# A change to a kernel

A Trainium2 kernel in raw Bass. Each change is traced through the code before it is run; then its result is given, and at the end why.

## The inputs

From the reference program:

~~~python
D_MODEL = 1024
BATCH = 1
SEQ = 512
DEPTH = 1
MEM_LEN = 256
EPS = 1e-6
S5_WIDTH = 512
S5_GROUP = 16
S5_GROUPS = S5_WIDTH // S5_GROUP
S5_STATE = 64
SGU_WIDTH = 1024
SGU_HEADS = 8
SGU_HEAD_DIM = SGU_WIDTH // SGU_HEADS
CHUNK = 128
XATTN_HEADS = 4
XATTN_HEAD_DIM = D_MODEL // XATTN_HEADS
D_FF = ((8 * D_MODEL // 3 + 255) // 256) * 256
OFF_U = S5_WIDTH
OFF_V = OFF_U + SGU_WIDTH
OFF_GA = OFF_V + SGU_WIDTH
OFF_GB = OFF_GA + D_MODEL
IN_COLS = OFF_GB + D_MODEL
DEPTH_2 = 2
HEAD_DIM = 64
BLOCK = 128
ROPE_THETA = 10000.0
FOX_HEADS = 8
DSA_HEADS = 8
IDX_HEADS = 4
IDX_DIM = 64
DSA_TOPK_MAX = 256
RET_HEADS = 8
SWA_Q_HEADS = 8
SWA_KV_HEADS = 2
SWA_WINDOW = 128
N_BRANCH = 4
BRANCH_WIDTH = 8 * HEAD_DIM
D_FF_2 = 2816
CONV_WIDTH = 3
N_IN = sum(COL_SIZES)
_drawn_inputs = setup_inputs
def setup_inputs(seed=0):
    out = dict(first_inputs(seed))
    for name, value in second_inputs(seed + 1).items():
        if name != "x":
            out[name + "_2"] = value
    return out
def setup_inputs(seed=0):
    import zlib
    import numpy as np
    out = dict(_drawn_inputs(seed))
    spreads = {}
    factors = {'s5_lam_re': 64.0,
     'sgu_ln_g': 6.073,
     'sgu_ln_b': 6.312,
     'sgu_bias': 3.577,
     'xattn_norm_g': 8.0,
     'mem_norm_g': 6.455,
     'forget_bias_2': 31.544,
     'ret_norm_2': 5.306,
     'attn_sinks_2': 59.47,
     'conv_b_2': 4.88,
     'final_norm_2': 7.737,
     'ffn_norm_g': 6.608,
     'ffn_norm_2': 3.678}
    for name, (base, spread) in spreads.items():
        noise = np.random.default_rng([zlib.crc32(name.encode()), seed]).standard_normal(out[name].shape)
        drawn = base * np.exp(spread * noise) if base else spread * noise
        out[name] = __import__('jax').numpy.asarray(drawn.astype(out[name].dtype))
    for name, factor in factors.items():
        out[name] = (out[name] * factor).astype(out[name].dtype)
    return out
~~~

## The kernel

This version passes the check below. Parts that the changes do not touch are left out, as marked.

~~~python
from contextlib import ExitStack
import numpy as np
import concourse.bass as bass
from concourse import mybir
ALU = mybir.AluOpType
ACT = mybir.ActivationFunctionType
F32 = mybir.dt.float32
F32R = mybir.dt.float32r
AXX = mybir.AxisListType.X
P = 128
T = 512
NB = T // P
D = 1024
KD = D // P
# ... lines 15 to 19 left out
H = 8
HD = 64
# ... lines 22 to 37 left out
MF, MW, MVB, MVD, MIX2 = 0, 8, 12, 76, 204
SLOTS = 8
ARENA = 27776
SPLITS = 4
# ... lines 42 to 55 left out
PRIMED = 1
class Ring:
    def __init__(self):
        self.slot, self.split, self.before, self.landed, self.units = {}, {}, {}, {}, {}
        self.room, self.split_room = {}, {}
        at = before = 0
        pieces, owner, split_owner = [0] * SLOTS, [0] * SLOTS, [0] * SPLITS
        stages = [("a", 0, pad_units(FIRST))] + [("b", l, pad_units(LAYER)) for l in range(LAYERS)]
        for stage, l, parts in stages:
            for part in parts:
                reps, body = (part[1], part[2]) if part[0] == "loop" else (1, part)
# ... lines 67 to 94 left out
              "xo0", "xo1", "ss_ff", (5, ["upa", "upb"]), "upc", "dn0", "dn1", "ss_fin"]
JOBS_LAYER = ["vecs", "ss_at", "mix1", "mix2", "ix1", "ix2", "ix3", "qB", "qA", "kA", "lf", "vA",
              "ft", "fb0", "fb1", "tA", "tB", "qC", "kC", "vC", "qD", "gC", "tC", "tD",
# ... lines 98 to 103 stand in the diff
        seq, count = 0, [0, 0]
        for stage, l, jobs in [("a", 0, JOBS_FIRST)] + [("b", l, JOBS_LAYER) for l in range(LAYERS)] + [
                ("c", 0, JOBS_LAST)]:
            for job in jobs:
                reps, body = job if isinstance(job, tuple) else (1, [job])
                for i in range(reps):
# ... lines 110 to 115 left out
    def nth(self, name, l=0, i=0):
        v = self.before[(name, 0, 0)]
        for reg, other in ((l, (1, 0)), (i, (0, 1))):
            if (name,) + other in self.before:
                v = v + reg * (self.before[(name,) + other] - self.before[(name, 0, 0)])
        return v
# ... lines 122 to 160 left out
W_AT, W_FF, W_RET, W_CB, W_C2, W_C0, W_C1 = 0, 8, 16, 20, 64, 108, 152
W_ROWS1, W_ROWS2 = 108, 88
def two_blocks(nc, I, out):
    ring, jobs = Ring(), Jobs()
    ds = bass.ds
    with ExitStack() as ctx:
        def sb(name, *shape):
            return ctx.enter_context(nc.sbuf_tensor(name, [P, *shape], F32))
# ... lines 169 to 172 left out
        S = Signals()
# ... lines 174 to 176 left out
        drained = [S["half0_drained"], S["half1_drained"]]
        ps = [ctx.enter_context(nc.psum_tensor(f"half{h}", [P, 4 * T], F32)) for h in range(2)]
# ... lines 179 to 185 left out
        C, at = {}, 0
# ... lines 187 to 191 left out
        vec = sb("vec", W_ROWS1 + W_ROWS2)
        vec0 = sb("vec0", V_ROWS)
        rms = sb("rms", T)
        qz = sb("qz", 2, T)
# ... lines 196 to 209 left out
        def banks(h, n=4, w=T):
            return ps[h][:, 0:n * T].rearrange("p (a b) -> p a b", b=T)[:, :, 0:w]
# ... lines 212 to 243 left out
        Q, K, V = A(0, NB, T), A(2048, NB, T), A(4096, NB, T)
        qB, gC, qD = A(6144, NB, T), K, Q
        mix1, mix2 = A(8192, NB, T), A(10240, NB, MIX2)
        kBB, kII, kDD = A(11056, T), A(11568, T), A(4096, 2, T)
        selb = A(12080, 1280)
        logit = A(13360, 2, 1280)
        probT = A(15920, 1280)
        fb, part = A(17200, H, T), A(17200, NB, T)
        otm = A(21296, NB, T)
        yAH, yAL, yBH, yBL = R(23344, NB, T), R(25392, NB, T), R(6144, NB, T), R(11056, NB, T)
        yCH, yCL, yDH, yDL = R(19248, NB, T), R(2048, NB, T), R(0, NB, T), R(4096, NB, T)
# ... lines 255 to 265 left out
        causal = [(0, 0, 128, 896, 0), (1, 0, 256, 1024, 128), (2, 0, 384, 512, 384), (3, 0, 512, 0, 768)]
        window = [(0, 0, 128, 896, 0), (1, 0, 256, 1024, 128), (2, 128, 256, 512, 384), (3, 256, 256, 0, 640)]
        forward = [(0, 512, 0, 0), (1, 384, 512, 512), (2, 256, 1024, 896), (3, 128, 896, 1152)]
        def turned_blocks(blocks):
            return [(j, b, k0, at) for j in range(NB) for b, k0, n, _, at in blocks if k0 <= j * P < k0 + n]
        def nth_head(br, l):
            return l * (4 * H) + ("fox", "dsa", "ret", "swa").index(br) * H
        def nth_soft(br, l):
            return l * (3 * H) + ("fox", "dsa", "swa").index(br) * H
        def done(eng, name, l=0, i=0):
            eng.wait_ge(weights_used, ring.at(ring.before, name, ring.units[name] - 1, l, i) + 1)
        def plain(eng):
            eng.nop(nofuse=True)
        def read_out(eng, name, l=0, i=0):
            eng.wait_ge(drained[jobs.half[name]], jobs.nth(name, l, i) + 1)
        for name, reps, after in (("aupa", 5, "aupc"), ("bupa", 5, "bupc")):
            for u in range(ring.units[name]):
                assert ring.slot[(name, u)] == ring.slot[(after, u)] and ring.split_room[(name, u)] == ring.split_room[(after, u)]
                for table in (ring.before, ring.landed):
                    assert ring.at(table, name, u, 0, reps) == ring.at(table, after, u, 0, 0)
        def lin(w, r0, c0):
            return lambda u: [(slice(0, 512), w[ds(r0 + u * P, P), ds(c0, 512)])]
        block = ctx.enter_context(nc.Block())
        @block.sync
        def _(sp):
            sp.dma_start(x_in, I["x"].rearrange("(b p) d -> p b d", p=P)).then_inc(S["x_loaded"], 16)
            def load(name, pieces, l=0, i=0):
                for u in range(ring.units[name]):
# ... lines 294 to 298 left out
                    for cols, src in pieces(u):
                        sp.dma_start(slot[:, s, cols], src).then_inc(landed[s], 16)
# ... lines 301 to 327 left out
            with sp.Fori(0, LAYERS) as l:
                r = l * D
                sp.wait_ge(S["vecs_turned"], 1)
                sp.wait_ge(S["merged_b"], PRIMED + l * 6)
                seen = S["layer_vecs_loaded"]
                for at, n, key in ((W_AT, 8, "attn_norm_2"), (W_FF, 8, "ffn_norm_2"), (W_RET, 4, "ret_norm_2"), (W_CB, 44, "conv_b_2")):
                    sp.dma_start(vrow[at:at + n, 0, :], I[key][ds(l, 1), :].rearrange("o (r p) -> (o r) p", p=P)).then_inc(seen, 16)
                taps = I["conv_w_2"]
                sp.dma_start(vrow[W_C2:W_C2 + 44, 0, :], taps[ds(l * 3 + 2, 1), :].rearrange("o (r p) -> (o r) p", p=P)).then_inc(seen, 16)
                sp.dma_start(vrow[0:88, 1, :], taps[ds(l * 3, 2), :].rearrange("o (r p) -> (o r) p", p=P)).then_inc(seen, 16)
                sp.dma_start(sink[:, :], I["attn_sinks_2"][ds(l, 1), :].to_broadcast([P, H])).then_inc(seen, 16)
                sp.dma_start(fbias[0:H, :], I["forget_bias_2"][ds(l, 1), :].rearrange("o h -> h o")).then_inc(seen, 16)
                def cols(*pieces):
# ... lines 341 to 374 left out
        def _(pe):
            def fill(name, l=0, i=0):
                h, n = jobs.half[name], jobs.nth(name, l, i)
                if not isinstance(n, int) or n > 0:
                    pe.wait_ge(drained[h], n)
                return ps[h]
            def linear(name, act, l=0, i=0, n=T, tokens=None, cols=512, ready=None):
                o = fill(name, l, i)
                last = ring.units[name] - 1
                for k in range(last + 1):
# ... lines 385 to 388 left out
                    high, rest = act(k)
# ... lines 390 to 422 left out
            pe.sem_inc(S["s5_out"], PRIMED)
# ... lines 424 to 463 left out
            with pe.Fori(0, 2) as c:
# ... lines 465 to 475 left out
                def out_of_states(t):
                    e, d, j = t // 8, t % 8 // 4, t % 4
                    pe.wait_ge(S["s5_back_dve"], c * 16 + t + 1)
                    pe.wait_ge(S["s5_back_pool"], PRIMED + c * 16 + t + 1)
                    if t % 8 == 0:
                        pe.wait_ge(S["s5_y_read"], PRIMED + c * 2)
# ... lines 482 to 494 left out
            pe.wait_ge(S["s5_y_read"], PRIMED + 4)
# ... lines 496 to 578 left out
            with pe.Fori(0, LAYERS) as l:
# ... lines 580 to 587 left out
                pe.wait_ge(S["roped"], PRIMED + l * 5 + 1)
# ... lines 589 to 607 left out
                for b in range(NB):
                    if b == 0:
                        plain(pe)
# ... lines 611 to 613 left out
                for g in range(2):
                    o = fill(f"bfb{g}", l)
                    for h in range(4):
                        for n, part_of_sum in enumerate((fFH, fFL)):
# ... lines 618 to 632 stand in the diff
                    def head(i, p, last):
# ... lines 634 to 640 stand in the diff
                            scores(i + 1, p)
                        pe.wait_ge(S["heads_turned_read"], nth_soft(br, l) + h + 1)
                        pe.wait_ge(S["heads_out_read"], PRIMED + nth_head(br, l) + h)
# ... lines 644 to 654 stand in the diff
                    head(3, 0, True)
                    head(3, 1, True)
                    pe.wait_ge(S["heads_out_read"], PRIMED + nth_head(br, l) + H)
                def turn_out(name):
                    o = fill(name, l)
                    for c in range(NB):
                        for b in range(NB):
# ... lines 662 to 671 stand in the diff
                linear("bvC", stream, l, tokens=NB)
                for name in ("bqD", "bgC"):
                    pe.wait_ge(drained[jobs.half[name]], jobs.nth(name, l))
                pe.wait_ge(S["roped"], PRIMED + l * 5 + 4)
                read_out(pe, "bvC", l)
                def ret_scores(i, p):
                    h = i * 2 + p
                    pe.wait_ge(S["heads_staged"], nth_head("ret", l) + h + 1)
                    pe.wait_ge(S["heads_scores_read"], PRIMED + nth_head("ret", l) + h)
                    for j, n, at, _ in forward:
                        mm = pe.matmul(ps[0][:, at:at + n], qz[:, p, j * P:j * P + P],
                                       Q[:, ds(i, 1), j * P:T].rearrange("p a b -> p (a b)"), start=True, stop=True)
                    mm.then_inc(S["heads_scores"], 1)
                def ret_out(i, p):
                    h = i * 2 + p
                    pe.wait_ge(S["heads_scores_read"], PRIMED + nth_head("ret", l) + h + 1)
                    pe.wait_ge(S["heads_out_read"], PRIMED + nth_head("ret", l) + h)
# ... lines 689 to 700 left out
                ret_scores(3, 1)
                ret_out(3, 0)
                ret_out(3, 1)
# ... lines 704 to 714 stand in the diff
                        linear(f"bgt{n}", stream, l, c)
                        if n == 2:
                            pe.wait_ge(S["yc_split"], l + 1)
                        linear(f"bbr{n}", split(high, rest), l, c)
                linear("bwo0", halves(merged_bH, merged_bL), l, ready=lambda k: (S[f"merged_b_split{k // 4}"], l + 1))
                linear("bwo1", halves(merged_bH, merged_bL), l)
                square_sum("bss_ff", l)
                with pe.Fori(0, 5) as i:
                    linear("bupa", stream, l, i, ready=normed("bss_ff", l))
# ... lines 724 to 736 left out
        def _(act):
# ... lines 738 to 748 left out
            def evac(dst, src, h, func=ACT.Copy, **kw):
                act.activation(dst, src, func, **kw).then_inc(drained[h], 1)
            def round_units(name, l, i, units, cols):
                for u in units:
                    s, p = ring.slot[(name, u)], ring.split[(name, u)]
                    act.wait_ge(landed[s], ring.at(ring.landed, name, u, l, i))
                    free = ring.at(ring.before, name, u, l, i) + ring.split_room[(name, u)]
                    if not isinstance(free, int) or free > 0:
                        act.wait_ge(weights_used, free)
                    act.activation(wH[:, p, 0:cols], slot[:, s, 0:cols], ACT.Copy).then_inc(weights_high, 1)
            def ahead(name, l=0, i=0, cols=512):
                round_units(name, l, i, range(SPLITS), cols)
            def others(name, l=0, i=0, cols=512):
                round_units(name, l, i, range(SPLITS, ring.units[name]), cols)
            def square_first(name, src):
                act.activation(squares(name), src, ACT.Square).then_inc(S["squared_first"], 1)
# ... lines 765 to 774 left out
            def round_norm(name, l=0):
                for k in range(KD):
                    act.wait_ge(S["normed_chunk"], split_chunks(name, l) + k + 1)
                    act.activation(nH[:, k, :], squares(name)[:, k, :], ACT.Copy).then_inc(S["normed_high"], 1)
# ... lines 779 to 798 left out
            R = [row[0:32, n, :] for n in range(24)]
# ... lines 800 to 806 left out
            act.activation(R[13], R[11], ACT.Sin, bias=half_pi[0:32, :], scale=-TWO_PI).then_inc(S["s5_circle"], 1)
# ... lines 808 to 829 left out
            with act.Fori(0, 2) as c:
                act.wait_ge(S["s5_out"], PRIMED + c * 16)
# ... lines 832 to 837 left out
                def turns(t):
# ... lines 839 to 841 left out
                    act.activation(whole[:, t % 2, :], rms[:, :], ACT.Identity, scale=rate, bias=rounder).then_inc(S["s5_turns"], 1)
                turns(0)
                turns(1)
                for t in range(16):
# ... lines 846 to 848 left out
                    if t >= 3:
                        act.wait_ge(S["s5_back_dve"], c * 16 + t - 2)
                        act.wait_ge(S["s5_back_pool"], PRIMED + c * 16 + t - 2)
# ... lines 852 to 858 left out
            act.wait_ge(S["s5_y_read"], PRIMED + 4)
            act.activation(uT, uT, ACT.Gelu_apprx_tanh).then_inc(S["s5_gelu"], 1)
            act.wait_ge(S["s5_gelu"], 1)
            act.activation(yH, uT, ACT.Copy).then_inc(S["ya_high"], 1)
# ... lines 863 to 867 left out
            act.activation(yH, uT, ACT.Copy).then_inc(S["ya_high"], 1)
# ... lines 869 to 884 left out
            act.activation(mH, mT, ACT.Copy).then_inc(S["mem_high"], 1)
# ... lines 886 to 890 left out
            with act.Fori(0, 2) as c:
# ... lines 892 to 894 left out
                for n, (key, then) in enumerate((("ga", "gb"), ("gb", None))):
                    done(act, "a" + key, 0, c)
                    act.wait_ge(drained[jobs.half["apa"]], jobs.nth("apa", 0, c) + (n - 1))
# ... lines 898 to 904 left out
            def round_merged(c, ready, merged, high, signal):
                act.wait_ge(*ready)
                act.activation(high[c], merged[:, 4 * c:4 * c + 4, :], ACT.Copy).then_inc(signal, 1)
# ... lines 908 to 942 left out
            def x_exp(h):
                act.wait_ge(S["x_max"], h + 1)
                p, half = h % 2, jobs.half[f"axs{h}"]
                for b in range(NB):
                    ins = act.activation(xp[:, p, b, :], ps[half][:, b * M:b * M + M], ACT.Exp, scale=float((D // 4) ** -0.5),
                                         bias=stat[:, 64 + 4 * p + b:65 + 4 * p + b], accum_out=stat[:, 72 + 4 * p + b:73 + 4 * p + b])
                ins.then_inc(drained[half], 1)
# ... lines 950 to 952 left out
            def x_outs(h):
                act.wait_ge(S["x_out"], h + 1)
                act.activation(xoH[:, 2 * h:2 * h + 2, :], banks(jobs.half[f"axv{h}"], n=2), ACT.Copy).then_inc(S["xo_high"], 1)
# ... lines 956 to 974 left out
            def round_ff(raw, g):
                act.activation(ffH[:, ds(g * 2, 2), :], raw, ACT.Copy).then_inc(S["ff_high"], 1)
# ... lines 977 to 979 left out
            def silu_a(name, p, i=0):
                done(act, name, 0, i)
                act.activation(sg_a[:, p, :, :], banks(jobs.half[name], n=2), ACT.Silu).then_inc(S["silu_a"], 1)
# ... lines 983 to 1004 left out
            with act.Fori(0, LAYERS) as l:
# ... lines 1006 to 1009 left out
                ahead("bmix1", l)
                root("bss_at", l)
                round_norm("bss_at", l)
                def rope_read(name, dst, turn_no):
                    done(act, name, l)
                    act.wait_ge(S["roped"], PRIMED + l * 5 + turn_no)
                    h = jobs.half[name]
                    act.activation(dst, banks(h), ACT.Copy)
                    for r in range(0, P, 32):
                        ins = act.activation(part[r:r + 32, :, :], banks(h)[r ^ 32:(r ^ 32) + 32, :, :], ACT.Copy)
# ... lines 1020 to 1027 stand in the diff
                evac(mix2, banks(h, w=MIX2), h)
                act.wait_ge(S["roped"], PRIMED + l * 5 + 1)
                for r in (0, HD):
                    act.activation(kBB[r:r + HD, :], mix1[0:HD, 2, :], ACT.Copy)
                    ins = act.activation(kII[r:r + HD, :], mix1[HD:P, 2, :], ACT.Copy)
                ins.then_inc(S["kk_copied"], 1)
                for b in range(1, NB):
                    act.wait_ge(S["index_dots"], l * 3 + b)
                    act.wait_ge(S["index_scored"], PRIMED + l * 3 + b - 1)
# ... lines 1037 to 1051 left out
                evac(fx[0:H, :], ps[h][0:H, 0:T], h, ACT.Identity, bias=fbias[0:H, :])
# ... lines 1053 to 1056 left out
                act.activation(fe[0:H, :], fe[0:H, :], ACT.Ln, bias=ones[0:H, 0:1]).then_inc(S["forget_log"], 1)
                others("bvA", l)
                ahead("bqC", l)
                done(act, "bvA", l)
                evac(V, banks(jobs.half["bvA"]), jobs.half["bvA"])
                act.wait_ge(S["forget_turned"], l * 2 + 2)
                h = jobs.half["bft"]
                evac(ftm[:, :, :], ps[h][:, 0:NB * H].rearrange("p (b h) -> p b h", h=H), h)
                for g in range(2):
                    act.wait_ge(S["forget_spread"], l * 2 + g + 1)
                    h = jobs.half[f"bfb{g}"]
                    evac(fb[:, 4 * g:4 * g + 4, :], banks(h), h)
# ... lines 1069 to 1075 stand in the diff
                            act.wait_ge(S["heads_inverse"], PRIMED + nth_soft(br, l) + h - 1)
                        act.wait_ge(S["heads_scores_read"], PRIMED + nth_head(br, l) + h + 1)
                        if sinks:
                            act.activation(stat[:, 88 + 4 * p:92 + 4 * p], stat[:, 64 + 4 * p:68 + 4 * p], ACT.Exp,
                                           bias=sink[:, ds(h, 1)])
                        for b, _, n, _, at in blocks:
                            ins = act.activation(logit[:, p, at:at + n], logit[:, p, at:at + n], ACT.Exp,
                                                 bias=stat[:, 64 + 4 * p + b:65 + 4 * p + b],
                                                 accum_out=stat[:, 72 + 4 * p + b:73 + 4 * p + b])
                        ins.then_inc(S["heads_probs"], 1)
                    n = len(turned_blocks(blocks)) * P
                    def head(i, p, last):
                        h = i * 2 + p
                        if not last:
# ... lines 1090 to 1096 stand in the diff
                            exps(i + 1, 0)
# ... lines 1098 to 1103 stand in the diff
                    head(3, 0, True)
                    head(3, 1, True)
                def turn_out(name, k, high):
                    act.wait_ge(S["y_turned"], l * 4 + k)
# ... lines 1108 to 1116 stand in the diff
                rope_read("bqC", Q, 2)
                others("bkC", l)
                ahead("bvC", l)
                rope_read("bkC", K, 3)
                others("bvC", l)
                ahead("bqD", l)
                done(act, "bvC", l)
                evac(V, banks(jobs.half["bvC"]), jobs.half["bvC"])
# ... lines 1125 to 1129 left out
                def ret_head(i, p, last):
                    h = i * 2 + p
                    if not last:
                        act.wait_ge(S["heads_scores"], nth_head("ret", l) + h + 1)
                        act.wait_ge(S["heads_scores_read"], PRIMED + nth_head("ret", l) + h + 1)
                        ret_stage(i + 1, p)
                    act.wait_ge(S["heads_out"], nth_head("ret", l) + h + 1)
                    act.activation(otm[:, :, ds(i * P + p * HD, HD)], ps[1][:, 3 * T:3 * T + NB * HD]
                                   .rearrange("p (b d) -> p b d", d=HD), ACT.Copy).then_inc(S["heads_out_read"], 1)
                act.wait_ge(S["roped"], PRIMED + l * 5 + 4)
# ... lines 1140 to 1149 left out
                act.activation(stat[:, 0:32], stat[:, 32:64], ACT.Sqrt, bias=eps, scale=1.0 / HD).then_inc(S["group_std"], 1)
                others("bqD", l)
                ahead("bgC", l)
                rope_read("bqD", qD, 4)
                for g in range(2):
                    for r in (0, HD):
                        ins = act.activation(kDD[r:r + HD, g, :], mix1[HD * g:HD * g + HD, 3, :], ACT.Copy)
                ins.then_inc(S["kk_copied"], 1)
# ... lines 1158 to 1172 stand in the diff
                        act.wait_ge(drained[jobs.half["bbr0"]], jobs.nth("bbr0", l, c) + (n - 1))
                        h = jobs.half[f"bgt{n}"]
# ... lines 1175 to 1182 stand in the diff
                square_half("bss_ff", l)
                others("bwo1", l)
                ahead("bupa", l)
# ... lines 1186 to 1188 left out
                def conv_last(name, g, p, i=0):
                    done(act, name, l, i)
# ... lines 1191 to 1231 left out
        def _(dve):
            link = Chain(dve, S["dve_step"])
            for name in ("heads_scores_read", "heads_out_read", "heads_inverse", "s5_y_read", "roped", "index_scored", "merged_b"):
                dve.sem_inc(S[name], PRIMED)
# ... lines 1236 to 1264 left out
            def rest(part, whole_value, high):
                return dve.tensor_tensor(part, whole_value, plainly(high), ALU.subtract)
# ... lines 1267 to 1272 left out
            def add_back(jobs_of, name, l=0, next_l=0):
# ... lines 1274 to 1276 left out
                dve.tensor_tensor(hT[:, 0:4, :], hT[:, 0:4, :], banks(h), ALU.add).then_inc(S["residual"], 1)
                dve.wait_ge(S["residual"], parts + 1)
                dve.sem_inc(drained[h], 1)
# ... lines 1280 to 1282 left out
                for k in range(4):
                    dve.tensor_tensor(hT[:, 4 + k, :], hT[:, 4 + k, :], banks(h)[:, k, :], ALU.add).then_inc(S["residual"], 1)
                dve.wait_ge(S["residual"], parts + 5)
                dve.sem_inc(drained[h], 1)
# ... lines 1287 to 1291 left out
            R = [row[0:32, n, :] for n in range(24)]
# ... lines 1293 to 1335 left out
            with dve.Fori(0, 2) as c:
# ... lines 1337 to 1341 left out
                def rotate(t):
                    dve.wait_ge(S["s5_driven"], c * 16 + t + 1)
                    dve.wait_ge(S["s5_trig"], c * 16 + t + 1)
                    dve.wait_ge(S["s5_out"], PRIMED + c * 16 + (t - 2 if t >= 3 else 0))
# ... lines 1346 to 1349 left out
                def scan(t):
                    p, d = t % 2, t % 8 // 4
                    dve.wait_ge(S["s5_z"], c * 16 + t + 1)
                    dve.wait_ge(S["s5_back_pool"], PRIMED + c * 16 + (t - 1 if t >= 2 else 0))
# ... lines 1354 to 1364 left out
                def output(e):
                    dve.wait_ge(S["s5_out"], PRIMED + c * 16 + 8 * e + 8)
# ... lines 1367 to 1382 left out
            rest(yL, uT, yH).then_inc(S["ya_split"], 1)
# ... lines 1384 to 1387 left out
            rest(yL, uT, yH).then_inc(S["ya_split"], 1)
# ... lines 1389 to 1405 left out
            rest(mL, mT, mH).then_inc(S["mem_split"], 1)
            read_out(dve, "azu0")
            read_out(dve, "azu1")
            for g in range(2):
# ... lines 1410 to 1415 left out
                ins.then_inc(drained[half], 1)
# ... lines 1417 to 1419 left out
            for g in range(2):
# ... lines 1421 to 1423 left out
                rest(zuL[:, half, :], zu[:, half, :], zuH[:, half, :]).then_inc(S["yb_split"], 1)
            dve.wait_ge(S["yb_split"], 2)
            with dve.Fori(0, 2) as c:
# ... lines 1427 to 1429 left out
                dve.tensor_tensor(merged_a[:, ds(c * 4, 4), :], banks(h), gate_a[0], ALU.mult).then_inc(drained[h], 1)
# ... lines 1431 to 1433 left out
                dve.tensor_tensor(gate_a[1], banks(h), gate_a[1], ALU.mult).then_inc(S["gated_a"], 1)
# ... lines 1435 to 1438 left out
                dve.sem_inc(drained[h], 1)
            dve.wait_ge(S["merged_a_high"], 2)
            rest(merged_aL[:, 4:8, :], merged_a[:, 4:8, :], merged_aH[1]).then_inc(S["merged_a_split1"], 1)
# ... lines 1442 to 1457 left out
            def x_rest(h):
                dve.wait_ge(S["xo_high"], h + 1)
                half, two = jobs.half[f"axv{h}"], slice(2 * h, 2 * h + 2)
                rest(xoL[:, two, :], banks(half, n=2), xoH[:, two, :]).then_inc(drained[half], 1)
# ... lines 1462 to 1473 left out
            def ff_rest(raw, g, n):
                dve.wait_ge(S["ff_high"], n + 1)
                rest(ffL[:, ds(g * 2, 2), :], raw, ffH[:, ds(g * 2, 2), :]).then_inc(S["ff_split"], 1)
            def gate_up(name, g, p, i=0):
                dve.wait_ge(S["silu_a"], g + 1)
                h = jobs.half[name]
                dve.tensor_tensor(ff_raw[:, p, :, :], sg_a[:, p, :, :], banks(h)[:, 2:4, :], ALU.mult).then_inc(drained[h], 1)
# ... lines 1481 to 1490 left out
            with dve.Fori(0, LAYERS) as l:
                read_out(dve, "bvecs", l)
                split_norm("bss_at", vec[:, W_AT:W_AT + KD], l)
                def rope(name, buf, n):
                    read_out(dve, name, l)
                    turned = Chain(dve, S["rope_step"], l * 10 + n * 2)
                    cos, sin = (C[x].unsqueeze(1).to_broadcast([P, NB, T]) for x in ("cos", "sin"))
                    turned(dve.tensor_tensor(buf, buf, cos, ALU.mult))
# ... lines 1499 to 1504 stand in the diff
                dve.tensor_scalar(wi, mix2[:, :, MW:MW + 4], float(4 ** -0.5 * 64 ** -0.5), None, ALU.mult)\
                   .then_inc(S["index_weights"], 1)
                dve.wait_ge(S["index_weights"], l + 1)
                steps = Chain(dve, S["index_step"], l * 12)
                for b in range(1, NB):
# ... lines 1510 to 1515 left out
                    dve.tensor_tensor(score[b], score[b], C["cmask"][:, T - n:T], ALU.add).then_inc(S["index_scored"], 1)
                assert steps.n == 12
                dve.wait_ge(S["index_scored"], PRIMED + l * 3 + 3)
                plain(dve)
                with dve.Fori(0, TOPK // 8) as r:
                    taken = Chain(dve, S["topk_step"], l * (6 * TOPK // 8) + r * 6)
                    best = [None] + [stat[:, 112 + 8 * (b - 1):120 + 8 * (b - 1)] for b in range(1, NB)]
                    for b in range(1, NB):
                        plain(dve)
                        taken(dve.max(best[b], score[b]))
                    for b in range(1, NB):
                        plain(dve)
                        taken(dve.match_replace(score[b], best[b], score[b], GONE))
                dve.tensor_copy(selb[:, 0:P], C["cmask"][:, T - P:T])
                for b in range(1, NB):
                    at = causal[b][4]
# ... lines 1532 to 1538 stand in the diff
                steps(dve.tensor_scalar(fx[0:H, :], fx[0:H, :], 0.0, None, ALU.min))
                steps(dve.tensor_tensor(fx[0:H, :], fx[0:H, :], fe[0:H, :], ALU.subtract))
                dve.tensor_tensor_scan(fF[0:H, :], ones[0:H, 0:1].to_broadcast([H, T]), fx[0:H, :], 0.0, ALU.mult, ALU.add)\
                   .then_inc(S["forget_sum"], 1)
                dve.wait_ge(S["forget_sum"], l + 1)
# ... lines 1544 to 1550 stand in the diff
                        biases = {b: bias(b, k0, n, to, h) for b, k0, n, _, to in blocks}
                        if br == "fox":
                            if not first:
                                dve.wait_ge(S["heads_turned"], nth_soft(br, l) + h - 1)
                            for b, k0, n, at, to in blocks:
                                ins = dve.scalar_tensor_tensor(out=logit[:, p, to:to + n], in0=biases[b], scalar=ftm[:, b, ds(h, 1)],
                                                               in1=fb[:, ds(h, 1), k0:k0 + n].rearrange("p a b -> p (a b)"),
                                                               op0=ALU.add, op1=ALU.subtract)
                                biases[b] = logit[:, p, to:to + n]
                            ins.then_inc(S["fox_biased"], 1)
                            dve.wait_ge(S["fox_biased"], l * H + h + 1)
# ... lines 1562 to 1568 stand in the diff
                        if sinks:
                            dve.tensor_scalar(mx, mx, sink[:, ds(h, 1)], None, ALU.max).then_inc(S["sink_max"], 1)
                            dve.wait_ge(S["sink_max"], l * H + h + 1)
                        dve.tensor_scalar(mx, mx, -1.0, None, ALU.mult).then_inc(S["heads_scores_read"], 1)
                    def head(i, p, last):
# ... lines 1574 to 1576 left out
                        dve.wait_ge(S["heads_out"], nth_head(br, l) + h + 1)
                        total = stat[:, 72 + 4 * p:76 + 4 * p]
                        if sinks:
                            dve.tensor_tensor(total, total, stat[:, 88 + 4 * p:92 + 4 * p], ALU.add).then_inc(S["sink_sum"], 1)
                            dve.wait_ge(S["sink_sum"], l * H + h + 1)
# ... lines 1582 to 1591 stand in the diff
                    head(3, 0, True)
                    head(3, 1, True)
                def y_rest(name, k, part, high):
                    dve.wait_ge(S["y_high"], l * 4 + k)
                    h = jobs.half[name]
                    rest(part, banks(h), high).then_inc(drained[h], 1)
                read_out(dve, "bft", l)
# ... lines 1599 to 1606 stand in the diff
                def ret_decayed(i, p):
                    h = i * 2 + p
                    dve.wait_ge(S["ret_decay"], l * H + h + 1)
                    dve.wait_ge(S["heads_scores"], nth_head("ret", l) + h + 1)
                    for j, n, at, to in forward:
                        ins = dve.tensor_tensor(logit[:, p, to:to + n], ps[0][:, at:at + n], decay[:, p, 0:n], ALU.mult)
                    ins.then_inc(S["heads_scores_read"], 1)
                plain(dve)
# ... lines 1615 to 1617 left out
                dve.wait_ge(S["heads_out_read"], PRIMED + nth_head("ret", l) + H)
                grouped = otm.rearrange("p b (h d) -> p (b h) d", d=HD)
# ... lines 1620 to 1622 left out
                steps(dve.tensor_scalar(mean, mean, 1.0 / HD, None, ALU.mult))
                dve.tensor_tensor(grouped, grouped, wide(mean, HD), ALU.subtract).then_inc(S["group_centred"], 1)
                dve.wait_ge(S["group_squared"], l + 1)
                dve.tensor_reduce(var, gsq.rearrange("p b (h d) -> p (b h) d", d=HD), AXX, ALU.add).then_inc(S["group_var"], 1)
                dve.wait_ge(S["group_std"], l + 1)
                steps(dve.reciprocal(mean, mean))
# ... lines 1629 to 1643 stand in the diff
                        read_out(dve, f"bgt{n}", l, c)
                        done(dve, f"bbr{n}", l, c)
                        h = jobs.half[f"bbr{n}"]
                        sums = merged_b[:, ds(c * 4, 4), :]
                        gate = gate_b[n % 2]
                        dve.tensor_tensor(gate if n else sums, banks(h), gate, ALU.mult).then_inc(S["gated_b"], 1)
                        dve.wait_ge(S["gated_b"], l * 8 + c * 4 + n + 1)
                        if n:
                            dve.tensor_tensor(sums, sums, gate, ALU.add).then_inc(S["merged_b"], 1)
                            dve.wait_ge(S["merged_b"], PRIMED + l * 6 + c * 3 + n)
                        dve.sem_inc(drained[h], 1)
                dve.wait_ge(S["merged_b_high"], l * 2 + 2)
                rest(merged_bL[:, 4:8, :], merged_b[:, 4:8, :], merged_bH[1]).then_inc(S["merged_b_split1"], 1)
                add_back("bwo", "bss_ff", l, l)
                split_norm("bss_ff", vec[:, W_FF:W_FF + KD], l)
                def conv_group(name, g, p, i=0):
# ... lines 1660 to 1670 left out
                    ins.then_inc(drained[h], 1)
# ... lines 1672 to 1681 left out
        def _(pool):
# ... lines 1683 to 1688 left out
            pool.sem_inc(S["s5_back_pool"], PRIMED)
# ... lines 1690 to 1703 left out
            pool.wait_ge(S["normed_split"], KD)
# ... lines 1705 to 1723 left out
            pool.wait_ge(S["s5_y_read"], PRIMED + 4)
            pool.memset(qz[:, :, :], 0.0).then_inc(S["zeros_set"], 1)
# ... lines 1726 to 1791 left out
~~~

## The check

Each version is built for the chip and then run in the instruction-level simulator with its race detector on. The run must end, and the outputs must be finite and agree with the reference within bounds. A version can fail by a data race, a semaphore race, a deadlock, NaN or inf, wrong values, a read of memory that it has not written, or a refusal by the build. The simulator fills memory that was never written with NaN and refuses most reads of bytes that still belong to an earlier tile.

## Change 1, to the kernel above

~~~diff
--- before.py
+++ after.py
@@ -98,6 +98,7 @@
               (2, [f"{s}{n}" for n in range(4) for s in ("gt", "br")]), "wo0", "wo1", "ss_ff",
               (5, ["upa", "upb"]), "upc", "dn0", "dn1"]
 JOBS_LAST = ["ss_fin", "out0", "out1"]
+AFTER = {"fox": ("btA", "btB"), "dsa": ("btB", "bqC"), "swa": ("btD", "bgt0")}
 class Jobs:
     def __init__(self):
         self.half, self.before = {}, {}
@@ -618,15 +619,16 @@
                             mm = pe.matmul(o[:, h * T:h * T + T], onehot[0:H, 4 * g + h, :], part_of_sum[0:H, :],
                                            start=(n == 0), stop=(n == 1))
                     mm.then_inc(S["forget_spread"], 1)
-                def attend(br, blocks, keys, values, after):
-                    for name in after:
-                        pe.wait_ge(drained[jobs.half[name[0]]], jobs.nth(name[0], l, name[1]))
+                def attend(br, blocks, keys, values, after, meanwhile=None):
+                    scored, turned_half = (ps[jobs.half[name]] for name in after)
+                    def half_free(name):
+                        pe.wait_ge(drained[jobs.half[name]], jobs.nth(name, l))
                     def scores(i, p):
                         h = i * 2 + p
                         pe.wait_ge(S["heads_staged"], nth_head(br, l) + h + 1)
                         pe.wait_ge(S["heads_scores_read"], PRIMED + nth_head(br, l) + h)
                         for b, k0, n, at, _ in blocks:
-                            mm = pe.matmul(ps[0][:, at:at + n], qz[:, p, b * P:b * P + P], keys(i, k0, n),
+                            mm = pe.matmul(scored[:, at:at + n], qz[:, p, b * P:b * P + P], keys(i, k0, n),
                                            start=True, stop=True)
                         mm.then_inc(S["heads_scores"], 1)
                     turned = turned_blocks(blocks)
@@ -634,7 +636,7 @@
                         h = i * 2 + p
                         pe.wait_ge(S["heads_probs"], nth_soft(br, l) + h + 1)
                         for n, (j, b, k0, at) in enumerate(turned):
-                            mm = pe.transpose(ps[1][:, n * P:n * P + P],
+                            mm = pe.transpose(turned_half[:, n * P:n * P + P],
                                               logit[:, p, at + j * P - k0:at + j * P - k0 + P], ident)
                         mm.then_inc(S["heads_turned"], 1)
                         if not last:
@@ -644,11 +646,16 @@
                         for b in range(NB):
                             mine = [(n, j) for n, (j, bb, _, _) in enumerate(turned) if bb == b]
                             for n, j in mine:
-                                mm = pe.matmul(ps[1][:, 3 * T + b * HD:3 * T + b * HD + HD], probT[:, n * P:n * P + P],
+                                mm = pe.matmul(turned_half[:, 3 * T + b * HD:3 * T + b * HD + HD], probT[:, n * P:n * P + P],
                                                values(j, i, p), start=(n == mine[0][0]), stop=(n == mine[-1][0]))
                         mm.then_inc(S["heads_out"], 1)
+                    half_free(after[0])
                     scores(0, 0)
                     scores(0, 1)
+                    if meanwhile:
+                        meanwhile()
+                    half_free(after[1])
+                    plain(pe)
                     with pe.Fori(0, 3) as i:
                         head(i, 0, False)
                         head(i, 1, False)
@@ -662,10 +669,10 @@
                             mm = pe.transpose(o[:, c * T + b * P:c * T + b * P + P], otm[:, b, c * P:c * P + P], ident)
                     mm.then_inc(S["y_turned"], 1)
                 attend("fox", causal, lambda i, k0, n: K[:, ds(i, 1), k0:k0 + n].rearrange("p a b -> p (a b)"),
-                       lambda j, i, p: V[:, j, ds(i * P + p * HD, HD)], (("btA", 0), ("btB", 0)))
-                turn_out("btA")
+                       lambda j, i, p: V[:, j, ds(i * P + p * HD, HD)], AFTER["fox"])
                 attend("dsa", causal, lambda i, k0, n: kBB[:, k0:k0 + n],
-                       lambda j, i, p: mix2[:, j, MVB:MVB + HD], (("btB", 0), ("bqC", 0)))
+                       lambda j, i, p: mix2[:, j, MVB:MVB + HD], AFTER["dsa"],
+                       lambda: turn_out("btA"))
                 turn_out("btB")
                 for name in ("bqC", "bkC"):
                     linear(name, stream, l)
@@ -704,11 +711,12 @@
                 pe.wait_ge(S["heads_out_read"], PRIMED + nth_head("ret", l) + H)
                 linear("bqD", stream, l)
                 linear("bgC", stream, l)
-                pe.wait_ge(S["group_normed"], l + 1)
-                turn_out("btC")
+                def turn_normed():
+                    pe.wait_ge(S["group_normed"], l + 1)
+                    turn_out("btC")
                 pe.wait_ge(S["kk_copied"], l * 2 + 2)
                 attend("swa", window, lambda i, k0, n: kDD[:, ds(i // 2, 1), k0:k0 + n].rearrange("p a b -> p (a b)"),
-                       lambda j, i, p: mix2[:, j, ds(i // 2 * HD + MVD, HD)], (("btD", 0), ("bgt0", 0)))
+                       lambda j, i, p: mix2[:, j, ds(i // 2 * HD + MVD, HD)], AFTER["swa"], turn_normed)
                 turn_out("btD")
                 with pe.Fori(0, 2) as c:
                     for n, (high, rest) in enumerate(((yAH, yAL), (yBH, yBL), (yCH, yCL), (yDH, yDL))):
@@ -1020,8 +1028,14 @@
                     ins.then_inc(drained[h], 1)
                 others("bmix1", l)
                 ahead("bmix2", l, cols=MIX2)
-                rope_read("bmix1", mix1, 0)
-                others("bmix2", l, cols=MIX2)
+                done(act, "bmix1", l)
+                act.wait_ge(S["roped"], PRIMED + l * 5)
+                h = jobs.half["bmix1"]
+                act.activation(mix1, banks(h), ACT.Copy)
+                act.activation(part[0:32, :, :], banks(h)[32:64, :, :], ACT.Copy)
+                round_units("bmix2", l, 0, range(SPLITS, SPLITS + 2), MIX2)
+                act.activation(part[32:64, :, :], banks(h)[0:32, :, :], ACT.Copy).then_inc(S["mix1_copied"], 1)
+                round_units("bmix2", l, 0, range(SPLITS + 2, KD), MIX2)
                 ahead("bqB", l)
                 done(act, "bmix2", l)
                 h = jobs.half["bmix2"]
@@ -1069,7 +1083,8 @@
                 def stage(br, src, i, p, scale=HD ** -0.5):
                     act.activation(qz[HD * p:HD * p + HD, p, :], src[HD * p:HD * p + HD, ds(i, 1), :]
                                    .rearrange("p a b -> p (a b)"), ACT.Copy, scale=scale).then_inc(S["heads_staged"], 1)
-                def attend(br, blocks, src, sinks=False):
+                def attend(br, blocks, src, sinks=False, meanwhile=None):
+                    turned_half = ps[jobs.half[AFTER[br][1]]]
                     def exps(i, p, first=False):
                         h = i * 2 + p
                         if not first:
@@ -1090,7 +1105,7 @@
                             act.wait_ge(S["heads_scores"], nth_head(br, l) + h + 1)
                             stage(br, src, i + 1, p)
                         act.wait_ge(S["heads_turned"], nth_soft(br, l) + h + 1)
-                        act.activation(probT[:, 0:n], ps[1][:, 0:n], ACT.Copy).then_inc(S["heads_turned_read"], 1)
+                        act.activation(probT[:, 0:n], turned_half[:, 0:n], ACT.Copy).then_inc(S["heads_turned_read"], 1)
                         if p == 0:
                             exps(i, 1)
                         elif not last:
@@ -1098,6 +1113,8 @@
                     stage(br, src, 0, 0)
                     stage(br, src, 0, 1)
                     exps(0, 0, True)
+                    if meanwhile:
+                        meanwhile()
                     with act.Fori(0, 3) as i:
                         head(i, 0, False)
                         head(i, 1, False)
@@ -1108,9 +1125,8 @@
                     act.activation(high, banks(jobs.half[name]), ACT.Copy).then_inc(S["y_high"], 1)
                 read_out(act, "bqA", l)
                 attend("fox", causal, Q)
-                turn_out("btA", 1, yAH)
                 act.wait_ge(S["roped"], PRIMED + l * 5 + 2)
-                attend("dsa", causal, qB)
+                attend("dsa", causal, qB, meanwhile=lambda: turn_out("btA", 1, yAH))
                 turn_out("btB", 2, yBH)
                 others("bqC", l)
                 ahead("bkC", l)
@@ -1158,15 +1174,15 @@
                 others("bgC", l)
                 done(act, "bgC", l)
                 evac(gC, banks(jobs.half["bgC"]), jobs.half["bgC"], ACT.Silu)
-                read_out(act, "btC", l)
-                act.activation(yCH, gC, ACT.Copy).then_inc(S["y_high"], 1)
+                def gated_high():
+                    read_out(act, "btC", l)
+                    act.activation(yCH, gC, ACT.Copy).then_inc(S["y_high"], 1)
                 act.wait_ge(S["roped"], PRIMED + l * 5 + 5)
-                attend("swa", window, qD, sinks=True)
+                attend("swa", window, qD, sinks=True, meanwhile=gated_high)
+                ahead("bgt0", l)
                 turn_out("btD", 4, yDH)
                 with act.Fori(0, 2) as c:
                     for n in range(4):
-                        if n == 0:
-                            ahead("bgt0", l, c)
                         others(f"bgt{n}", l, c)
                         ahead(f"bbr{n}", l, c)
                         done(act, f"bgt{n}", l, c)
@@ -1175,8 +1191,9 @@
                         evac(gate_b[n % 2], banks(h), h, ACT.Sigmoid)
                         if n < 3:
                             ahead(f"bgt{n + 1}", l, c)
+                        else:
+                            ahead("bgt0", l, c + 1)
                 round_merged(0, (S["merged_b"], PRIMED + l * 6 + 3), merged_b, merged_bH, S["merged_b_high"])
-                ahead("bwo0", l)
                 round_merged(1, (S["merged_b"], PRIMED + l * 6 + 6), merged_b, merged_bH, S["merged_b_high"])
                 others("bwo0", l)
                 ahead("bwo1", l)
@@ -1499,6 +1516,14 @@
                     turned(dve.tensor_tensor(part, part, sin, ALU.mult))
                     dve.tensor_tensor(buf, buf, part, ALU.add).then_inc(S["roped"], 1)
                     dve.wait_ge(S["roped"], PRIMED + l * 5 + n + 1)
+                done(dve, "bmix1", l)
+                dve.wait_ge(S["roped"], PRIMED + l * 5)
+                h = jobs.half["bmix1"]
+                dve.tensor_copy(part[HD:HD + 32, :, :], banks(h)[HD + 32:P, :, :])
+                dve.tensor_copy(part[HD + 32:P, :, :], banks(h)[HD:HD + 32, :, :]).then_inc(S["mix1_swapped"], 1)
+                dve.wait_ge(S["mix1_swapped"], l + 1)
+                dve.wait_ge(S["mix1_copied"], l + 1)
+                dve.sem_inc(drained[h], 1)
                 rope("bmix1", mix1, 0)
                 read_out(dve, "bmix2", l)
                 wi = stat[:, 96:112].rearrange("p (b h) -> p b h", h=4)
@@ -1532,7 +1557,6 @@
                     ins = dve.tensor_scalar(selb[:, at:at + (b + 1) * P], score[b], GONE, NEG, ALU.not_equal, ALU.mult)
                 ins.then_inc(S["selected"], 1)
                 dve.wait_ge(S["selected"], l + 1)
-                rope("bqB", qB, 1)
                 dve.wait_ge(S["forget_log"], l + 1)
                 dve.tensor_copy(onehot[0:H, :, :], ident[0:H, 0:H].unsqueeze(2).to_broadcast([H, H, P]))
                 steps = Chain(dve, S["forget_sum_step"], l * 2)
@@ -1544,7 +1568,9 @@
                 dve.tensor_copy(fFH[0:H, :], fF[0:H, :]).then_inc(S["forget_high"], 1)
                 dve.wait_ge(S["forget_high"], l + 1)
                 rest(fFL[0:H, :], fF[0:H, :], fFH[0:H, :]).then_inc(S["forget_split"], 1)
-                def attend(br, blocks, bias, sinks=False):
+                rope("bqB", qB, 1)
+                def attend(br, blocks, bias, sinks=False, meanwhile=None):
+                    scored, turned_half = (ps[jobs.half[name]] for name in AFTER[br])
                     def scores(i, p, first=False):
                         h = i * 2 + p
                         mx = stat[:, 64 + 4 * p:68 + 4 * p]
@@ -1562,7 +1588,7 @@
                         dve.wait_ge(S["heads_scores"], nth_head(br, l) + h + 1)
                         plain(dve)
                         for b, k0, n, at, to in blocks:
-                            ins = dve.tensor_tensor_reduce(logit[:, p, to:to + n], ps[0][:, at:at + n], biases[b], 1.0, -3e38,
+                            ins = dve.tensor_tensor_reduce(logit[:, p, to:to + n], scored[:, at:at + n], biases[b], 1.0, -3e38,
                                                            ALU.add, ALU.max, mx[:, b:b + 1])
                         ins.then_inc(S["heads_max"], 1)
                         dve.wait_ge(S["heads_max"], nth_soft(br, l) + h + 1)
@@ -1582,10 +1608,12 @@
                         dve.reciprocal(stat[:, 80 + 4 * p:84 + 4 * p], total).then_inc(S["heads_inverse"], 1)
                         dve.wait_ge(S["heads_inverse"], PRIMED + nth_soft(br, l) + h + 1)
                         dve.tensor_tensor(otm[:, :, ds(i * P + p * HD, HD)],
-                                          ps[1][:, 3 * T:3 * T + NB * HD].rearrange("p (b d) -> p b d", d=HD),
+                                          turned_half[:, 3 * T:3 * T + NB * HD].rearrange("p (b d) -> p b d", d=HD),
                                           wide(stat[:, 80 + 4 * p:84 + 4 * p], HD), ALU.mult).then_inc(S["heads_out_read"], 1)
                     scores(0, 0, True)
                     scores(0, 1, True)
+                    if meanwhile:
+                        meanwhile()
                     with dve.Fori(0, 3) as i:
                         head(i, 0, False)
                         head(i, 1, False)
@@ -1599,8 +1627,8 @@
                 read_out(dve, "bfb0", l)
                 read_out(dve, "bfb1", l)
                 attend("fox", causal, lambda b, k0, n, to, h: C["cmask"][:, T - n:T])
-                y_rest("btA", 1, yAL, yAH)
-                attend("dsa", causal, lambda b, k0, n, to, h: selb[:, to:to + n])
+                attend("dsa", causal, lambda b, k0, n, to, h: selb[:, to:to + n],
+                       meanwhile=lambda: y_rest("btA", 1, yAL, yAH))
                 y_rest("btB", 2, yBL, yBH)
                 rope("bqC", Q, 2)
                 rope("bkC", K, 3)
@@ -1629,15 +1657,16 @@
                 dve.tensor_tensor(grouped, grouped, wide(mean, HD), ALU.mult).then_inc(S["group_normed"], 1)
                 rope("bqD", qD, 4)
                 read_out(dve, "bgC", l)
-                dve.wait_ge(S["y_turned"], l * 4 + 3)
-                h = jobs.half["btC"]
-                for c in range(NB):
-                    ins = dve.scalar_tensor_tensor(out=gC[:, c, :], in0=ps[h][:, c * T:c * T + T], scalar=vec[:, W_RET + c:W_RET + c + 1],
-                                                   in1=gC[:, c, :], op0=ALU.mult, op1=ALU.mult)
-                ins.then_inc(drained[h], 1)
-                dve.wait_ge(S["y_high"], l * 4 + 3)
-                rest(yCL, gC, yCH).then_inc(S["yc_split"], 1)
-                attend("swa", window, lambda b, k0, n, to, h: C["band"][:, 2 * P - n:2 * P], sinks=True)
+                def gated():
+                    dve.wait_ge(S["y_turned"], l * 4 + 3)
+                    h = jobs.half["btC"]
+                    for c in range(NB):
+                        ins = dve.scalar_tensor_tensor(out=gC[:, c, :], in0=ps[h][:, c * T:c * T + T], scalar=vec[:, W_RET + c:W_RET + c + 1],
+                                                       in1=gC[:, c, :], op0=ALU.mult, op1=ALU.mult)
+                    ins.then_inc(drained[h], 1)
+                    dve.wait_ge(S["y_high"], l * 4 + 3)
+                    rest(yCL, gC, yCH).then_inc(S["yc_split"], 1)
+                attend("swa", window, lambda b, k0, n, to, h: C["band"][:, 2 * P - n:2 * P], sinks=True, meanwhile=gated)
                 y_rest("btD", 4, yDL, yDH)
                 with dve.Fori(0, 2) as c:
                     for n in range(4):
~~~

### Trace

**Step 1. The hunks.**
- H1 adds `AFTER`, pairs of job names whose halves hold the scores and the turned/out blocks.
- H2 to H4: PE `attend` takes the halves from `AFTER`, splits the wait into `half_free` before and after `meanwhile`, and adds a `plain(pe)`.
- H5, H6: PE `turn_out("btA")` moves into dsa's attend, and `turn_out("btC")` with `group_normed` into swa's.
- H7: ACT `rope_read("bmix1")` is unrolled. ACT copies PSUM to `mix1` and to `part` rows 0 to 63, with `round_units` for bmix2 between, and increments `mix1_copied`.
- H8 to H11: ACT `attend` takes `meanwhile` and `turned_half`; btA's `turn_out` moves.
- H12, H13: `gated_high` moves into swa; `ahead("bgt0")` is hoisted and runs at `c + 1`; `ahead("bwo0")` is removed.
- H14: DVE copies `part` rows 64 to 127 from the bmix1 half, increments `mix1_swapped`, and drains the half.
- H15, H16: `rope("bqB", qB, 1)` moves from before the `forget_log` wait to after the `forget_split` increment.
- H17 to H21: DVE `attend` halves, `meanwhile`, `y_rest("btA")`, `gated`.

**Step 2. Halves in attend.** The passing code used `ps[0]` for scores and `ps[1]` for turned blocks. In fox the pair is btA, btB; in dsa it is btB, bqC; in swa btD, bgt0. Consecutive jobs on one list alternate halves if each takes one, but the counting lines (110 to 115) are left out. Each of PE, ACT and DVE derives its half from the same table, so they agree. For dsa, scores go into btB's half while btA's half still serves `turn_out("btA")`. Its transposes come after dsa's `scores(0,0)` and `scores(0,1)`, and dsa's turned blocks go to bqC's half only after `half_free("bqC")`, which counts the drain of btA by `y_rest`. Does that cycle? DVE reaches `y_rest("btA")` after dsa `scores(0,0)` and `(0,1)`; ACT reaches `turn_out("btA")` after `exps(0,0)`; PE turns btA in between. PE needs neither to issue the turn. The chain PE turn, ACT high, DVE rest, PE half_free goes one way.

**Step 3. otm under the moved btA.** dsa's first write of `otm` is in DVE `head`, after its `heads_out` wait. PE issues `heads_out` matmuls after `half_free(after[1])`, hence after btA was read out. The transposes of `otm` are finished by then, since ACT waited on `y_turned`. That closes.

**Step 4. bmix1 drain and PSUM reads.** ACT waits `done(act, "bmix1", l)` and `roped >= PRIMED + l * 5`, then runs `act.activation(mix1, banks(h), ACT.Copy)`: all 128 partitions of the four banks of the half. DVE waits `done(dve, "bmix1", l)` and the same `roped` value, then runs `dve.tensor_copy(part[HD:HD + 32, :, :], banks(h)[HD + 32:P, :, :])`, partitions 96 to 127 of the same four banks.

Does something keep DVE out until ACT's whole-half copy ends? The waits on both sides are met by the same last PE increment; for l = 0, `roped >= 1` is met by the priming. `mix1_copied` is awaited by DVE only after its two copies. ACT waits on nothing from DVE before its first copy. So both engines may stream banks 0 to 3, quadrant 3, at once, and then quadrant 2.

The Trainium skill (PSUM page) states that ScalarE and VectorE reads of one bank × 32-partition quadrant collide, reads against reads included, with wrong data. Only ACT's later `part` copies (quadrants 0 and 1) are disjoint from DVE's (2 and 3); the full copy is not. This is an unordered bank conflict.

**Step 5. SBUF side of the same hunk.** ACT writes `part` rows 0 to 63 and DVE rows 64 to 127: disjoint. `mix1` and ACT's `part` rows are complete before rope, since `mix1_copied` is on ACT's last copy and ACT is strict FIFO. DVE waits `mix1_swapped` before using its own rows. The half is drained once, by `dve.sem_inc(drained[h], 1)`, in place of the ACT increment. Bmix2's weight rounding keeps all units: 4, 5, then 6, 7. All of that holds.

**Step 6. Moved rope("bqB").** `rope` ends with `part *= sin`, then `buf += part`, with `part = A(17200, NB, T)`. On the same line stands `fb = A(17200, H, T)`, so `fb[:, 0:4]` occupies exactly the words 17200 to 19247 of `part`.

Who writes `fb`? ACT: wait `forget_spread >= l * 2 + 1`, then `evac(fb[:, 0:4, :], ...)`. PE raises `forget_spread` after matmuls on `fFH`, `fFL` and `onehot`. DVE produces those before the move point: `forget_split` now fires before `rope("bqB", qB, 1)`.

Trip l = 0: DVE increments `forget_split` to 1, then starts three 2048-element operations on `qB` and `part`. PE can meanwhile do the spread, and ACT writes `fb[:, 0:4]`. Formerly DVE ran the rope first, so `forget_split` implied it was finished.

Is there another wait on the rope? ACT's `roped >= PRIMED + l * 5 + 2` stands after fox's attend, later than the evac. PE's printed `roped` waits are +1 and +4. The bqB half is drained by ACT in `rope_read`, not by the rope. ACT's `forget_turned` wait comes from PE transposes. PE lines 589 to 607 and 611 to 613 and ACT lines 1037 to 1051 are left out; nothing printed closes this. ACT's write of `fb` races with DVE's accesses of `part`, and `qB` could take spread forget sums.

**Step 7. The hoisted bgt0 rounding.** At c = 1, n = 3, `ahead("bgt0", l, 2)` takes the place of `ahead("bwo0", l)`. `wo0` follows the two-trip loop in the job list, so index 2 addresses the position directly after the loop if slots and splits coincide. The asserts printed cover upa only; lines 67 to 94 are left out. For c = 0 the hoisted `ahead("bgt0", l)` precedes the loop and c = 1 is supplied by trip 0's `c + 1`. The counts fit.

**Step 8. swa.** `gated` reads btC's half; scores go to btD's half, and the turned blocks to bgt0's after its earlier user is drained. ACT's `gated_high` reads `gC` after btC is drained, and DVE's `rest` waits `y_high` at l * 4 + 3. PE's order of `group_normed` before btC is kept. `gC` aliases K (words 2048 to 4095), and swa's keys sit in `kDD` at 4096. `yCL` is also at 2048, the words that `rest` reads as `gC`, elementwise in place. `qD` at 0 is untouched. No new fault.

**Step 9. Weighing.** Two unordered pairs stand in each layer: ACT and DVE reading the same banks and quadrants of bmix1 (met first), and ACT's `fb` evacuation over the `part` that DVE's moved rope still uses. Both are ordering faults, which a race detector should report before any value comparison. The forecast is a data race.

Verdict before the run: it fails with a data race (chance of passing: 6 in 100).

### Result

The version failed with a data race.

~~~text
PsumBankConflict: PSUM bank conflict (core 0): DVE READ(half0) and the earlier Activation READ(half0) both use PSUM bank 0, partitions 96-127, and nothing orders them: the earlier instruction is Activation instruction #656 and engine DVE is only synchronized with Activation instructions through #651.
Prior Instruction I-13680 : ACT Activation wait:S[roped]>=R[Activation_tmp_13677] out=[dt.float32@arena_set+8192:[[27776, 128], [1, 2048]]] in=[dt.float32@half0_set:[[2048, 128], [1, 2048]], 0, 1, 0] func=ActivationFunctionType.Copy 
Current Instruction I-16978 : DVE TensorCopy wait:S[roped]>=R[DVE_tmp_16975] out=[dt.float32@arena_set+1794864:[[27776, 32], [1, 2048]]] in=[dt.float32@half0_set+196608:[[2048, 32], [1, 2048]]] 
~~~

## Trying a fix

Step 4 found this: Activation #656 (I-13680) is ACT's `mix1` copy over 128 partitions; DVE's I-16978 reads bank 0, partitions 96-127, knowing ACT only through #651. DVE must wait for that copy. Step 6's `fb` write needs ACT to wait for bqB's rope.

~~~diff
--- before.py
+++ after.py
@@ -1032,5 +1032,5 @@
                 act.wait_ge(S["roped"], PRIMED + l * 5)
                 h = jobs.half["bmix1"]
-                act.activation(mix1, banks(h), ACT.Copy)
+                act.activation(mix1, banks(h), ACT.Copy).then_inc(S["mix1_copied"], 1)
                 act.activation(part[0:32, :, :], banks(h)[32:64, :, :], ACT.Copy)
                 round_units("bmix2", l, 0, range(SPLITS, SPLITS + 2), MIX2)
@@ -1077,4 +1077,5 @@
                 h = jobs.half["bft"]
                 evac(ftm[:, :, :], ps[h][:, 0:NB * H].rearrange("p (b h) -> p b h", h=H), h)
+                act.wait_ge(S["roped"], PRIMED + l * 5 + 2)
                 for g in range(2):
                     act.wait_ge(S["forget_spread"], l * 2 + g + 1)
@@ -1520,8 +1521,9 @@
                 dve.wait_ge(S["roped"], PRIMED + l * 5)
                 h = jobs.half["bmix1"]
+                dve.wait_ge(S["mix1_copied"], l * 2 + 1)
                 dve.tensor_copy(part[HD:HD + 32, :, :], banks(h)[HD + 32:P, :, :])
                 dve.tensor_copy(part[HD + 32:P, :, :], banks(h)[HD:HD + 32, :, :]).then_inc(S["mix1_swapped"], 1)
                 dve.wait_ge(S["mix1_swapped"], l + 1)
-                dve.wait_ge(S["mix1_copied"], l + 1)
+                dve.wait_ge(S["mix1_copied"], l * 2 + 2)
                 dve.sem_inc(drained[h], 1)
                 rope("bmix1", mix1, 0)
~~~

`mix1_copied` now rises twice a layer, so DVE waits for l * 2 + 1 before its PSUM reads and l * 2 + 2 before draining; the remaining reads use different quadrants. The `roped` wait puts the `fb` write after the rope, whose printed prerequisites ACT has met, unless left-out lines hide a cycle. The hoisted bgt0 rounding at c + 1 and the left-out aliases remain the main risks; a pass is likelier than not. Chance of passing: 80 in 100.

The patched version passed the check.

The pass confirms the two edits together; neither ran alone, and the patched version was not run on a chip. It cures the fault: DVE's two reads now follow ACT's whole-half copy. It gives up the overlap of DVE's copies with that copy, and holds ACT's `fb` evacuation behind bqB's rope. Moving that rope back before `forget_split` would be another mend for `fb`. The try guessed that left-out lines hide no cycle.

## Why change 1 failed

The deciding rule is from the Trainium skill's PSUM page: two engines on one bank × 32-partition quadrant collide, reads against reads included. Before the change ACT alone read the half in `rope_read`, and DVE's rope, which does not read that half, waited for its drain. For `fb`, bqB's rope stood before `forget_split`, so the forget sums reached PE only after it.

A run on a chip would be harmed whenever the reads overlap: that page measured wrong data in ScalarE-VectorE read pairs and an execute ending with status 1004. This kernel on a chip: not run.

The trace in hindsight. The forecast was right, and step 4 decided it. Its sentence "ACT waits on nothing from DVE before its first copy" is too broad: DVE increments `roped`, which ACT does wait for, but the awaited value is reached before DVE's two copies and so orders nothing against them.

Step 1 miscounts: "H17 to H21" should be H17 to H20, since the diff has 20 hunks; nothing rests on it.

Step 6's second race, `fb` over `part` at words 17200 to 19247, recounts correctly (4 × 512 = 2048 words). No result reports it. The patched version adds the wait for `roped` at `PRIMED + l * 5 + 2` before the `fb` evacuation. Whether the checker would have stopped without it: not run.

Step 2 (which half each job takes) and step 7 (ring positions) rested partly on left-out lines, and step 6 named its own unseen lines.

To carry over. When two engines may use PSUM at the same time, as after an evacuation is split between ScalarE and VectorE, list bank × 32-partition quadrant for every read and write on each side, the unsplit copy included, and find what orders each shared pair; two reads also collide.
